# A change to a kernel

A Trainium2 kernel in Tile. Each change is traced through the code before it is run; then its result is given, and at the end why.

## The reference

~~~python
import jax, jax.numpy as jnp
from jax import lax
import numpy as np
D_MODEL = 1024
BATCH = 1
SEQ = 512
DEPTH = 1
CHUNK = 64
D_CONV = 512
CONV_WIDTH = 31
N_HEADS = 8
HEAD_DIM = 64
D_ATTN = N_HEADS * HEAD_DIM
D_MIX = D_CONV + D_ATTN
Q_BLOCK = 128
D_FF = 2816
EPS = 1e-6
N_IN = 2 * D_CONV + 3 * D_ATTN + N_HEADS
kernel_name = "hybrid_conv_fox_macaron_block"
def rms_norm(x, g):
    xf = x.astype(jnp.float32)
    y = xf * lax.rsqrt(jnp.mean(xf * xf, axis=-1, keepdims=True) + EPS)
    return (y * g.astype(jnp.float32)).astype(x.dtype)
def layer_norm(x, g, b):
    xf = x.astype(jnp.float32)
    mu = jnp.mean(xf, axis=-1, keepdims=True)
    xc = xf - mu
    y = xc * lax.rsqrt(jnp.mean(xc * xc, axis=-1, keepdims=True) + EPS)
    return (y * g.astype(jnp.float32) + b.astype(jnp.float32)).astype(x.dtype)
def swiglu_ffn(h, w13, w2):
    gate, up = jnp.split(h @ w13, 2, axis=-1)
    return (jax.nn.silu(gate) * up) @ w2
def conv_module(a, g, conv_w, conv_b, ln_g, ln_b):
    u = a * jax.nn.sigmoid(g)
    u_pad = jnp.pad(u, ((0, 0), (CONV_WIDTH - 1, 0), (0, 0)))
    y = lax.conv_general_dilated(
        u_pad, conv_w[:, None, :].astype(u.dtype), window_strides=(1,), padding="VALID",
        dimension_numbers=("NWC", "WIO", "NWC"), feature_group_count=D_CONV)
    y = y + conv_b.astype(y.dtype)
    y = layer_norm(y, ln_g, ln_b)
    return jax.nn.silu(y)
def forgetting_attention(q, k, v, f_logit):
    seq = q.shape[1]
    log_f = jax.nn.log_sigmoid(f_logit.astype(jnp.float32))
    cum = jnp.cumsum(log_f, axis=1).transpose(0, 2, 1)
    scale = HEAD_DIM ** -0.5
    outs = []
    for i in range(seq // Q_BLOCK):
        q0, q1 = i * Q_BLOCK, (i + 1) * Q_BLOCK
        qb, kb, vb = q[:, q0:q1], k[:, :q1], v[:, :q1]
        s = jnp.einsum("bqhd,bkhd->bhqk", qb, kb, preferred_element_type=jnp.float32) * scale
        s = s + cum[:, :, q0:q1, None] - cum[:, :, None, :q1]
        qpos = jnp.arange(q0, q1)
        kpos = jnp.arange(q1)
        s = jnp.where(kpos[None, :] <= qpos[:, None], s, -jnp.inf)
        p = jax.nn.softmax(s, axis=-1)
        outs.append(jnp.einsum("bhqk,bkhd->bqhd", p.astype(vb.dtype), vb))
    return jnp.concatenate(outs, axis=1)
def setup_inputs(seed: int = 0) -> dict:
    key = jax.random.key(seed)
    ks = jax.random.split(key, 24)
    f32 = jnp.float32
    def nrm(k, shape, scale):
        return jax.random.normal(k, shape, f32) * scale
    def gain(k, shape):
        return 1.0 + 0.05 * jax.random.normal(k, shape, f32)
    L = DEPTH
    return {
        "x": jax.random.normal(ks[0], (BATCH, SEQ, D_MODEL), f32),
        "ffn1_norm": gain(ks[1], (L, D_MODEL)),
        "ffn1_w13": nrm(ks[2], (L, D_MODEL, 2 * D_FF), D_MODEL ** -0.5),
        "ffn1_w2": nrm(ks[3], (L, D_FF, D_MODEL), D_FF ** -0.5),
        "mix_norm": gain(ks[4], (L, D_MODEL)),
        "w_in": nrm(ks[5], (L, D_MODEL, N_IN), D_MODEL ** -0.5),
        "conv_w": nrm(ks[6], (L, CONV_WIDTH, D_CONV), CONV_WIDTH ** -0.5),
        "conv_b": nrm(ks[7], (L, D_CONV), 0.02),
        "conv_ln_g": gain(ks[8], (L, D_CONV)),
        "conv_ln_b": nrm(ks[9], (L, D_CONV), 0.02),
        "forget_b": jax.random.uniform(ks[10], (L, N_HEADS), f32, minval=1.0, maxval=4.0),
        "out_norm_conv": gain(ks[11], (L, D_CONV)),
        "out_norm_attn": gain(ks[12], (L, D_ATTN)),
        "w_out": nrm(ks[13], (L, D_MIX, D_MODEL), D_MIX ** -0.5),
        "ffn2_norm": gain(ks[14], (L, D_MODEL)),
        "ffn2_w13": nrm(ks[15], (L, D_MODEL, 2 * D_FF), D_MODEL ** -0.5),
        "ffn2_w2": nrm(ks[16], (L, D_FF, D_MODEL), D_FF ** -0.5),
        "final_norm": gain(ks[17], (D_MODEL,)),
    }
def reference(x, ffn1_norm, ffn1_w13, ffn1_w2, mix_norm, w_in, conv_w, conv_b, conv_ln_g,
              conv_ln_b, forget_b, out_norm_conv, out_norm_attn, w_out, ffn2_norm, ffn2_w13,
              ffn2_w2, final_norm):
    bsz, seq, _ = x.shape
    splits = [D_CONV, 2 * D_CONV, 2 * D_CONV + D_ATTN, 2 * D_CONV + 2 * D_ATTN,
              2 * D_CONV + 3 * D_ATTN]
    for l in range(DEPTH):
        x = x + 0.5 * swiglu_ffn(rms_norm(x, ffn1_norm[l]), ffn1_w13[l], ffn1_w2[l])
        h = rms_norm(x, mix_norm[l])
        proj = h @ w_in[l]
        a, g, q, k, v, fl = jnp.split(proj, splits, axis=-1)
        y_conv = conv_module(a, g, conv_w[l], conv_b[l], conv_ln_g[l], conv_ln_b[l])
        heads = (bsz, seq, N_HEADS, HEAD_DIM)
        y_attn = forgetting_attention(q.reshape(heads), k.reshape(heads), v.reshape(heads),
                                      fl + forget_b[l].astype(fl.dtype))
        y_attn = y_attn.reshape(bsz, seq, D_ATTN)
        y = jnp.concatenate([rms_norm(y_conv, out_norm_conv[l]),
                             rms_norm(y_attn, out_norm_attn[l])], axis=-1)
        x = x + y @ w_out[l]
        x = x + 0.5 * swiglu_ffn(rms_norm(x, ffn2_norm[l]), ffn2_w13[l], ffn2_w2[l])
    return rms_norm(x, final_norm)
_drawn_inputs = setup_inputs
def setup_inputs(seed=0):
    import zlib
    import numpy as np
    out = dict(_drawn_inputs(seed))
    spreads = {}
    factors = {'conv_b': 2.867, 'conv_ln_b': 5.665, 'ffn2_norm': 3.948}
    for name, (base, spread) in spreads.items():
        noise = np.random.default_rng([zlib.crc32(name.encode()), seed]).standard_normal(out[name].shape)
        drawn = base * np.exp(spread * noise) if base else spread * noise
        out[name] = __import__('jax').numpy.asarray(drawn.astype(out[name].dtype))
    for name, factor in factors.items():
        out[name] = (out[name] * factor).astype(out[name].dtype)
    return out
~~~

## The kernel

This version passes the check below. Parts that the changes do not touch are left out, as marked.

~~~python
from contextlib import ExitStack, contextmanager
import numpy as np
import concourse.bass as bass
import concourse.tile as tile
from concourse import mybir
from concourse._compat import with_exitstack
F32 = mybir.dt.float32
F32R = mybir.dt.float32r
BF16 = mybir.dt.bfloat16
AF = mybir.ActivationFunctionType
ALU = mybir.AluOpType
AX = mybir.AxisListType
P = 128
T = 512
D = 1024
KD = D // P
FF = 2816
NJ = FF // P
HALF = NJ // 2
DC = 512
NC = DC // P
TAPS = 31
H = 8
HD = 64
NT = T // P
VC = 260
EPS = 1e-6
BIG = 1e30
ORDER = "c0 c1 c2 c3 v a0 a1 n a2 a3 w0 w1 w2 w3"
EARLY = 2
PIECE = 2
WARM = 10
DVE_CONV = (1, 3)
STACK = (2, 3)
STORES = {1: 0, 4: 2, 7: 5}
LOADS, SPLITS, MISC, PT = 3, 2, 1, 1
BUFS = {"ew": 3, "sm": 4, "sq": 2, "pT": 4}
SEM = 0.15
COPY, ACT = 0.05, 0.07
PENALTY = 40.0
URGENT_IN, URGENT_STATS, URGENT_V, URGENT_LF, URGENT_LN, URGENT_END = 20.0, 200.0, 200.0, 200.0, 200.0, 200.0
URGENT_Q, URGENT_OUT, URGENT = 3.0, 3.0, 50.0
G_FFN1, G_MIX, G_FFN2, G_FINAL, G_OC, G_OA, G_LNG, G_LNB, G_CB = 0, 8, 16, 24, 32, 36, 40, 44, 48
G_CW = 52
G_FB = G_CW + NC * TAPS
N_G = G_FB + H
def f32(ap):
    return ap.bitcast(F32)
class View:
    _bytes = np.empty(0, np.uint8)
    def __init__(self, buf, steps, at):
        self.buf, self.steps, self.at = buf, steps, at
    def __getitem__(self, key):
        return View(self.buf, self.steps + [lambda ap: ap[key]], self.at[key])
    def bitcast(self, dt):
        return View(self.buf, self.steps + [lambda ap: ap.bitcast(dt)], self.at)
    def spread(self, n):
        return View(self.buf, self.steps + [lambda ap: ap.to_broadcast([n, T])], self.at)
    def ap(self):
        if self.buf.tile is None:
            self.buf.tile = self.buf.make()
        ap = self.buf.tile[:]
        for step in self.steps:
            ap = step(ap)
        return ap
    def region(self):
        row = self.buf.row
        p0, f0 = divmod(self.at.__array_interface__["data"][0] - self.buf.base, row)
        p1, f1 = p0 + self.at.shape[0], f0 + 1
        for n, st in zip(self.at.shape[1:], self.at.strides[1:]):
            f1 += (n - 1) * st
        return p0, p1, f0, f1
    @property
    def n(self):
        return self.at[0].size
class Buf:
    def __init__(self, make, dt, slots):
        self.make, self.dt, self.slots, self.tile = make, dt, slots, None
        self.uses, self.left = [], 0
class Slots:
    def __init__(self, n):
        self.free, self.queue = [0.0] * n, []
class Op:
    def __init__(self, engine):
        self.engine, self.emits, self.cost, self.table = engine, [], 0.0, None
        self.before, self.after, self.bufs = {}, [], []
        self.rank, self.waits, self.start, self.end, self.follows = 0.0, 0, 0.0, None, None
class Plan:
    SEM, SAME = SEM, {"V": 0.13, "S": 0.1, "G": 0.13, "PE": 0.0, "Q": 0.0}
    SWITCH = 1.3
    def __init__(self, tc):
        self.tc, self.ops, self.tags, self.joined, self.urgency = tc, [], {}, None, 0.0
    def tile(self, pool, shape, dt, tag, name, bufs=1):
        slots = self.tags.setdefault((id(pool), tag), Slots(bufs))
        buf = Buf(lambda: pool.tile(shape, dt, tag=tag, name=name, bufs=bufs), dt, slots)
        slots.queue.append(buf)
        size = int(np.prod(shape))
        if View._bytes.size < size:
            View._bytes = np.empty(size, np.uint8)
        at = View._bytes[:size].reshape(shape)
        buf.base, buf.row = at.__array_interface__["data"][0], size // shape[0]
        buf.keep = at
        return View(buf, [], at)
    def engine(self, name, target):
        return Engine(self, name, target)
    @contextmanager
    def urgent(self, by):
        before, self.urgency = self.urgency, by if self.urgency == 0.0 else self.urgency
        yield
        self.urgency = before
    def join(self, engine, follows=None):
        self.joined = None
        if engine is not None:
            self.joined = Op(engine)
            self.joined.follows = follows
        return self.joined
    def record(self, engine, target, method, args, kwargs):
        op = self.joined
        if op is None:
            op = Op(engine)
        if not op.emits:
            self.ops.append(op)
            op.rank = op.urgent = self.urgency
        out = kwargs.get("out", args[0] if args else None)
        writes = [out, kwargs.get("accum_out")]
        if method == "tensor_tensor_reduce":
            writes.append(args[-1])
        writes = [w for w in writes if isinstance(w, View)]
        reads = [v for v in list(args) + list(kwargs.values())
                 if isinstance(v, View) and not any(v is w for w in writes)]
        for views, is_write in ((reads, False), (writes, True)):
            for v in views:
                p0, p1, f0, f1 = v.region()
                kept = []
                for use in v.buf.uses:
                    o, w, a0, a1, b0, b1 = use
                    if (is_write or w) and a0 < p1 and p0 < a1 and b0 < f1 and f0 < b1:
                        if o is not op:
                            op.before[id(o)] = o
                        if is_write and p0 <= a0 and a1 <= p1 and f0 <= b0 and b1 <= f1:
                            continue
                    kept.append(use)
                kept.append((op, is_write, p0, p1, f0, f1))
                v.buf.uses = kept
                if v.buf not in op.bufs:
                    op.bufs.append(v.buf)
        cost, table = self.price(engine, method, args, kwargs, out)
        op.cost += cost
        op.table = table or op.table
        def emit():
            real = [a.ap() if isinstance(a, View) else a for a in args]
            kw = {k: a.ap() if isinstance(a, View) else a for k, a in kwargs.items()}
            ins = getattr(target, method)(*real, **kw)
            self.tc.stamp_issue_order_token(ins.ins, engine)
        op.emits.append(emit)
    def price(self, engine, method, args, kwargs, out):
        n = out.n if isinstance(out, View) else 512
        if engine == "PE":
            dt = args[1].buf.dt
            passes = 4 if dt == F32 and method == "matmul" else 2 if dt == F32 else 1
            part = args[1].at[0].size / P if method == "matmul" else 1
            return 0.003 + n * passes / 2400.0 * max(part, 0.25), None
# ... lines 163 to 177 left out
    def schedule(self):
        ops = self.ops
        for i, op in enumerate(ops):
            op.index = i
            for o in op.before.values():
                o.after.append(op)
            op.waits = len(op.before)
            for b in op.bufs:
                b.left += 1
# ... lines 187 to 194 left out
        ready = {e: [] for e in engines}
        table = None
        held = set()
        for op in ops:
            if not op.waits:
                ready[op.engine].append(op)
        order = []
        def earliest(op):
# ... lines 203 to 208 left out
            for b in op.bufs:
                if id(b) not in held:
                    if b.slots.queue[0] is not b or not b.slots.free:
                        return None
                    t = max(t, min(b.slots.free))
            return t
        while len(order) < len(ops):
            best = None
            for e in engines:
                pick = None
                for op in ready[e]:
                    t = earliest(op)
                    if t is None:
                        continue
                    t = max(t, clock[e])
                    rank = op.rank
                    if op.table is not None and op.table != table:
                        rank -= PENALTY
                    key = (t, -rank, op.index)
                    if pick is None or key < pick[0]:
                        pick = (key, t, op)
                if pick and (best is None or pick[1] < best[1]):
                    best = pick
            _, t, op = best
            e = op.engine
            ready[e].remove(op)
            cost = op.cost
            if op.table is not None and op.table != table:
                table = op.table
                cost += self.SWITCH
            op.start, op.end = t, t + cost
            clock[e] = op.end
            order.append(op)
            for b in op.bufs:
                if id(b) not in held:
                    held.add(id(b))
                    b.slots.queue.pop(0)
                    b.slots.free.remove(min(b.slots.free))
                b.left -= 1
                if b.left == 0:
                    b.slots.free.append(max(u[0].end for u in b.uses if u[0].end is not None) + self.SEM)
            for o in op.after:
                o.waits -= 1
                if o.waits == 0:
                    ready[o.engine].append(o)
        return order
    def run(self):
        order = self.schedule()
        for op in order:
            for emit in op.emits:
                emit()
class Engine:
    def __init__(self, plan, name, target):
        self.plan, self.name, self.target = plan, name, target
    def __getattr__(self, method):
        return lambda *args, **kwargs: self.plan.record(self.name, self.target, method, args, kwargs)
@with_exitstack
def block_kernel(ctx: ExitStack, tc, x_d, w13a, w2a, wag, wvf, wqk, wo, w13b, w2b, par_d, out_d):
    nc = tc.nc
    plan = Plan(tc)
    V, S, PE = plan.engine("V", nc.vector), plan.engine("S", nc.scalar), plan.engine("PE", nc.tensor)
    G, Q = plan.engine("G", nc.gpsimd), plan.engine("Q", nc.sync)
    sb = ctx.enter_context(tc.tile_pool(name="sb", bufs=1))
    pp = ctx.enter_context(tc.tile_pool(name="pp", bufs=1, space=bass.MemoryType.PSUM))
    dr = ctx.enter_context(tc.tile_pool(name="dr", bufs=1, space=bass.MemoryType.DRAM))
    def tile_(shape, tag, name, bufs=1, dt=F32):
        return plan.tile(sb, shape, dt, tag, name, bufs)
    def bank(tag, name, bufs=1):
        return plan.tile(pp, [P, T], F32, tag, name, bufs)
    def product_bank(name):
        return bank("mm", name, 3)
    def slot(n, name, dt=F32):
        return tile_([P, T], f"r{n}", name, 1, dt)
    par = tile_([P, N_G], "par", "par")
    with plan.urgent(6000.0):
        Q.dma_start(out=par, in_=par_d)
    x_all = tile_([P, KD, T], "x", "x")
    xs = [x_all[:, k] for k in range(KD)]
    ones = tile_([P, P], "ones", "ones")
    G.memset(ones, 1.0)
    warm = bank("cv", "warm")
    for i in range(WARM):
        PE.matmul(warm[:, :P], ones, ones, start=True, stop=True)
    mean = tile_([P, 32], "mean", "mean")
    G.memset(mean, 1.0 / DC)
    eps = tile_([P, 1], "eps", "eps")
    G.memset(eps, EPS)
    scrap = tile_([P, 1], "scrap", "scrap")
    with plan.urgent(6000.0):
        S.activation(scrap, eps, AF.Sqrt)
    ident = tile_([P, P], "ident", "ident")
    G.affine_select(out=ident, in_=ones, pattern=[[-1, P]], compare_op=ALU.is_equal, fill=0.0,
                    base=0, channel_multiplier=1)
    ident16 = tile_([P, P], "ident16", "ident16", 1, BF16)
    G.affine_select(out=ident16, in_=ones, pattern=[[-1, P]], compare_op=ALU.is_equal, fill=0.0,
                    base=0, channel_multiplier=1)
    sel = tile_([P, NT, P], "sel", "sel")
    G.memset(sel, 0.0)
    mask16 = tile_([P, P], "mask16", "mask16", 1, BF16)
    G.affine_select(out=mask16, in_=sel[:, 0], pattern=[[-1, P]], compare_op=ALU.is_ge, fill=BIG,
                    base=0, channel_multiplier=1)
    for g in range(NT):
        G.memset(sel[32 * g:32 * g + 1, g], 1.0)
    units = []
    for w13, w2 in ((w13a, w2a), (w13b, w2b)):
        for half in range(2):
            units += [(w13, NJ * half + i, KD, P) for i in range(NJ)]
            units += [(w2, KD * half + i, HALF, P) for i in range(KD)]
        if w13 is w13a:
            for piece in ORDER.split():
                n = int(piece[1:] or 0)
                units += {"c": [(wag, 2 * n, KD, P), (wag, 2 * n + 1, KD, P)],
                          "v": [(wvf, i, KD // 2, VC) for i in range(4)],
                          "a": [(wqk, 2 * n, KD, P), (wqk, 2 * n + 1, KD, P)],
                          "n": [], "w": [(wo, 2 * n, KD, P), (wo, 2 * n + 1, KD, P)]}[piece[0]]
    taken = [0]
    def unit():
        i = taken[0]
        taken[0] += 1
        src, idx, k, c = units[i]
        raw = tile_([P, k, c], "raw", f"raw{i}", LOADS)
        hi = tile_([P, k, c], "whi", f"whi{i}", SPLITS, F32R)
        lo = tile_([P, k, c], "wlo", f"wlo{i}", SPLITS, F32R)
        load_and_split(i, raw, hi, lo, 0, k)
        return hi, lo
    def load_and_split(i, raw, hi, lo, a, b):
        src, _, k, _ = units[i]
        Q.dma_start(out=raw[:, a:b], in_=src[units[i][1]].rearrange("p (k c) -> p k c", k=k)[:, a:b])
        S.copy(hi[:, a:b], raw[:, a:b])
        V.tensor_sub(lo[:, a:b], raw[:, a:b], f32(hi[:, a:b]))
    xh = [tile_([P, T], f"xh{k}", f"xh{k}", 1, F32R) for k in range(KD)]
    xl = [tile_([P, T], f"xl{k}", f"xl{k}", 1, F32R) for k in range(KD)]
    def split(hi, lo, src, gain):
        S.activation(hi, src, AF.Copy, scale=gain)
        V.scalar_tensor_tensor(lo, src, gain, f32(hi), ALU.mult, ALU.subtract)
    def split_x(k, g):
        split(xh[k], xl[k], xs[k], par[:, g + k:g + k + 1])
    class Stats:
        def __init__(self, name, n, tag="sq", tokens=T, place=("misc", MISC)):
            self.name, self.n, self.i, self.tag = name, n, 0, tag
            self.acc, self.parts = None, []
            self.w, self.place = tokens // NT, place
        def square(self, src, engine=S):
            sq = tile_([P, T], self.tag, f"sq_{self.name}{self.i}", BUFS[self.tag])[:, :NT * self.w]
            with plan.urgent(URGENT_STATS):
                if engine is S:
                    S.activation(sq, src, AF.Square)
                else:
                    engine.tensor_tensor(sq, src, src, ALU.mult)
            self.i += 1
            return sq
        def add(self, src, engine=V):
            if self.acc is None:
                self.acc = tile_([P, T], "ssq", f"ssq_{self.name}", 2)
                S.activation(self.acc, src, AF.Square)
            else:
                sq = self.square(src)
                with plan.urgent(URGENT_STATS):
                    engine.tensor_add(self.acc, self.acc, sq)
        def sum(self, piece, last, weight=None):
            w = self.w
            if not self.parts:
                self.ps = bank(self.place[0], f"ssq_{self.name}", self.place[1])
            self.parts.append(piece)
            with plan.urgent(URGENT_STATS):
                plan.join("PE")
                for g in range(NT):
                    PE.matmul(self.ps[32 * g:32 * (g + 1), :w], (ones if weight is None else weight)[:, :32],
                              piece[:, g * w:(g + 1) * w], start=len(self.parts) == 1, stop=last)
                plan.join(None)
        def spread(self, c):
            w = self.w
            pb = bank(self.place[0], f"rb_{self.name}", self.place[1])[:, :NT * w]
            plan.join("PE")
            for g in range(NT):
                PE.matmul(pb[:, g * w:(g + 1) * w], sel[:, g], c, start=True, stop=True)
            plan.join(None)
            return pb
        def rstd(self, keep=True):
            if self.acc is not None:
                self.sum(self.acc, True)
            w = self.w
            with plan.urgent(URGENT_STATS):
                c = self.compact = tile_([P, P], "rc", f"rc_{self.name}", 2)[:, :w]
                S.activation(c, self.ps[:, :w], AF.Sqrt, bias=eps, scale=1.0 / self.n)
                V.reciprocal(c, c)
                pb = self.spread(c)
                if not keep:
                    return pb
                r = tile_([P, T], "rstd", f"rstd_{self.name}", 2)
                S.copy(r, pb)
            return r
    stream = []
    def in_turn(step):
        for o in stream:
            step.before[id(o)] = o
    def product(ps, w, ah, al):
        hi, lo = w
        n = len(ah)
        first = None
        for k in range(n):
            step = plan.join("PE", first)
            if first is None:
                first = step
                if taken[0] > 3 or ready == []:
                    in_turn(step)
            PE.matmul(ps, hi[:, k], ah[k], start=k == 0, stop=False)
            PE.matmul(ps, hi[:, k], al[k], start=False, stop=False)
            PE.matmul(ps, lo[:, k], ah[k], start=False, stop=k == n - 1)
            plan.join(None)
        stream[:] = [step]
    def ffn(name, stats, g_next):
        rstd = None
        nstats = None
        for half in range(2):
            ah, al = [], []
            for j in range(HALF):
                pg, pu = (bank("s", f"{name}{n}{half}_{j}", 2) if name == "f1" and half == 0 and j == 1
                          else product_bank(f"{name}{n}{half}_{j}") for n in "gu")
                product(pg, unit(), xh, xl)
                if rstd is None:
                    rstd = stats.rstd()
                gn, un = (tile_([P, T], "ew", f"{name}{n}{half}_{j}", BUFS["ew"]) for n in ("gn", "un"))
                V.tensor_mul(gn, pg, rstd)
                S.activation(gn, gn, AF.Silu)
                product(pu, unit(), xh, xl)
                V.tensor_mul(un, pu, rstd)
                V.tensor_mul(un, un, gn)
                h = slot(2 * j, f"{name}ah{half}_{j}", F32R)
                l = slot(2 * j + 1, f"{name}al{half}_{j}", F32R)
                S.copy(h, un)
                V.tensor_sub(l, un, f32(h))
                ah.append(h)
                al.append(l)
            if half == 1:
                nstats = Stats(f"{name}n", D)
            for d in range(KD if half == 0 or g_next is not None else KD - 2):
                po = product_bank(f"{name}o{half}_{d}")
                product(po, unit(), ah, al)
                V.scalar_tensor_tensor(xs[d], po, 0.5, xs[d], ALU.mult, ALU.add)
                if half == 1:
                    if g_next is not None:
                        split_x(d, g_next)
                    if d < KD - 1:
                        nstats.add(xs[d])
                    else:
                        nstats.sum(nstats.square(xs[d]), False)
        if g_next is not None:
            return nstats
        acc = nstats.acc
        S.activation(scrap, acc[:, 0:1], AF.Sqrt)
        ws = [unit(), unit()]
        for part in range(2):
            ts = slice(part * (T // 2), (part + 1) * (T // 2))
            st = Stats(f"out{part}", D, tokens=T // 2, place=(("misc", MISC), ("s", 2))[part])
            st.sum(acc[:, ts], False)
            for d, w in ((KD - 2, ws[0]), (KD - 1, ws[1])):
                po = product_bank(f"{name}o{d}_{part}")[:, :T // 2]
                product(po, w, [a[:, ts] for a in ah], [a[:, ts] for a in al])
                with plan.urgent(URGENT_END):
                    V.scalar_tensor_tensor(xs[d][:, ts], po, 0.5, xs[d][:, ts], ALU.mult, ALU.add)
                    st.sum(st.square(xs[d][:, ts]), d == KD - 1)
            with plan.urgent(URGENT_END):
                r = st.rstd(False)
                for k in range(KD):
                    V.scalar_tensor_tensor(xs[k][:, ts], xs[k][:, ts], par[:, G_FINAL + k:G_FINAL + k + 1],
                                           r, ALU.mult, ALU.mult)
                    if k in STORES:
                        a = STORES[k]
                        Q.dma_start(out=out_d[:, a:k + 1, ts], in_=x_all[:, a:k + 1, ts])
    st = Stats("in", D)
    early = []
    for i in range(EARLY):
        early.append([tile_([P, KD, P], "raw", f"raw{i}", LOADS)]
                     + [tile_([P, KD, P], f"w{n}", f"w{n}{i}", SPLITS, F32R) for n in ("hi", "lo")])
    for k in range(KD):
        if k % PIECE == 0:
            for i in range(EARLY):
                with plan.urgent(5000.0 - 100 * k - 10 * i):
                    load_and_split(i, *early[i], k, k + PIECE)
        with plan.urgent(4950.0 - 100 * k):
            Q.dma_start(out=xs[k], in_=x_d[:, k, :])
            at_split = len(plan.ops)
            split_x(k, G_FFN1)
    ready = [e[1:] for e in early]
    raw = tile_([P, KD, P], "raw", f"raw{EARLY}", LOADS)
    w = tile_([P, 2, KD, P], "vt", f"w{EARLY}", 1, F32R)
    load_and_split(EARLY, raw, w[:, 0], w[:, 1], 0, KD)
    ready.append([w[:, 0], w[:, 1]])
    taken[0] = EARLY + 1
    last_split = plan.ops[at_split]
    for k in range(KD):
        first = len(plan.ops)
        with plan.urgent(URGENT_IN):
            st.add(xs[k])
        plan.ops[first].before[id(last_split)] = last_split
    later_unit = unit
    def unit():
        return ready.pop(0) if ready else later_unit()
    st = ffn("f1", st, G_MIX)
    one = slot(20, "one")
    G.memset(one, 1.0)
    conv = {}
    mix = {}
    def conv_tile(i):
        pg, pa = product_bank(f"pg{i}"), product_bank(f"pa{i}")
        product(pg, unit(), xh, xl)
        if not mix:
            mix["rstd"] = st.rstd()
        rstd = mix["rstd"]
        gn, an = tile_([P, T], "ew", f"gn{i}", BUFS["ew"]), tile_([P, T], "ew", f"an{i}", BUFS["ew"])
        V.tensor_mul(gn, pg, rstd)
        S.activation(gn, gn, AF.Sigmoid)
        product(pa, unit(), xh, xl)
        V.tensor_mul(an, pa, rstd)
        u = tile_([P, TAPS - 1 + T], f"u{i}", f"u{i}")
        G.memset(u[:, :TAPS - 1], 0.0)
        V.tensor_mul(u[:, TAPS - 1:], an, gn)
        acc = slot(16 + i, f"acc{i}")
        a = bank("cv", f"conv{i}") if i in DVE_CONV else acc
        for j in range(TAPS):
            w = par[:, G_CW + i * TAPS + j:G_CW + i * TAPS + j + 1]
            bias = par[:, G_CB + i:G_CB + i + 1]
            if i in DVE_CONV and j == 0:
                V.tensor_scalar(a, u[:, 0:T], w, bias, ALU.mult, ALU.add)
            elif i in DVE_CONV:
                V.scalar_tensor_tensor(a, u[:, j:j + T], w, a, ALU.mult, ALU.add)
            elif j == 0:
                S.activation(a, u[:, 0:T], AF.Identity, scale=w, bias=bias)
            else:
                t = tile_([P, T], "tap", f"tap{i}_{j}", 2)
                S.activation(t, u[:, j:j + T], AF.Copy, scale=w)
                G.tensor_add(a, a, t)
        if a is not acc:
            S.copy(acc, a)
        plan.urgency = 0.0
        conv[i] = acc
    vt = tile_([P, NT, H * HD], "vt", "vt")
    zf = tile_([P, NT, H], "zf", "zf")
    cum = []
    def values():
        plan.urgency = URGENT_V
        pr = bank("misc", "pr", MISC)
        PE.transpose(pr[:, :P], st.compact, ident)
        rcol = tile_([P, NT], "rcol", "rcol")
        V.tensor_copy(rcol, pr[:, 0:P:32])
        plan.urgency = 0.0
        for c in range(2):
            pv = [product_bank(f"pv{c}_{t}") if t < 2 else bank("s", f"pv{c}_{t}", 2) for t in range(NT)]
            for kh in range(2):
                hi, lo = unit()
                for t in range(NT):
                    ts_ = slice(t * P, (t + 1) * P)
                    o = pv[t][:, :VC]
                    head = None
                    for k in range(KD // 2):
                        kk = kh * (KD // 2) + k
                        step = plan.join("PE", head)
                        if head is None:
                            head = step
                            in_turn(step)
                        PE.matmul(o, xh[kk][:, ts_], hi[:, k], start=kk == 0, stop=False)
                        PE.matmul(o, xh[kk][:, ts_], lo[:, k], start=False, stop=False)
                        PE.matmul(o, xl[kk][:, ts_], hi[:, k], start=False, stop=kk == KD - 1)
                        plan.join(None)
                    stream[:] = [step]
            plan.urgency = URGENT_V
            for t in range(NT):
                rc = rcol[:, t:t + 1]
                S.activation(vt[:, t, 4 * HD * c:4 * HD * (c + 1)], pv[t][:, :4 * HD], AF.Copy, scale=rc)
                V.scalar_tensor_tensor(zf[:, t, 4 * c:4 * c + 4], pv[t][:, 4 * HD:VC], rc,
                                       par[:, G_FB + 4 * c:G_FB + 4 * c + 4], ALU.mult, ALU.add)
            plan.urgency = 0.0
        plan.urgency = URGENT_LF
        lf, e1, e2, e3 = (tile_([P, NT, H], n, n) for n in ("lf", "e1", "e2", "e3"))
        ps = plan.tile(pp, [P, 16, NT, H], F32, "pt", "e", PT)
        p1, p2, p3, p4 = (ps[:, n] for n in range(4))
        V.scalar_tensor_tensor(e1, zf, -1.0, zf, ALU.mult, ALU.min)
        S.activation(p1, e1, AF.Exp)
        plan.join("V")
        V.tensor_scalar(p2, p1, 2.0, None, ALU.add)
        V.reciprocal(e2, p2)
        V.tensor_mul(p3, p1, e2)
        V.tensor_mul(e1, p1, e2)
        V.tensor_mul(p4, p3, e1)
        V.tensor_scalar(e3, p4, 1.0 / 17.0, None, ALU.mult)
        for n in (15, 13, 11, 9, 7, 5, 3):
            V.scalar_tensor_tensor(e3, e3, 1.0 / n, p4, ALU.add, ALU.mult)
        V.scalar_tensor_tensor(e3, e3, 1.0, p3, ALU.add, ALU.mult)
        V.tensor_scalar(p2, zf, 0.0, None, ALU.min)
        V.scalar_tensor_tensor(lf, e3, -2.0, p2, ALU.mult, ALU.add)
        plan.join(None)
        for g in range(2):
            lfs = tile_([P, NT, P], "ew", f"lfs{g}", BUFS["ew"])
            G.memset(lfs, 0.0)
            V.tensor_copy(lfs[:, :, 0::32], lf[:, :, 4 * g:4 * g + 4])
            pc = bank("misc", f"pc{g}", MISC)
            plan.join("PE")
            for t in range(NT):
# ... lines 608 to 611 left out
            rows = plan.tile(dr, [4, T], F32, f"cum{g}", f"cumd{g}")
# ... lines 613 to 615 left out
        plan.urgency = 0.0
    yh, yl = [None] * 8, [None] * 8
    attn_stats = Stats("attn", DC, "sm")
    def attention(i):
        rstd = mix["rstd"]
        plan.urgency = URGENT_Q
        ps = product_bank(f"pq{i}")
# ... lines 623 to 627 left out
            qn = tile_([P, T], "ew", f"qn{i}", BUFS["ew"])
# ... lines 629 to 638 left out
        ps = product_bank(f"pk{i}")
# ... lines 640 to 653 left out
        plan.urgency = URGENT
        ck = []
        for b in range(2):
            h = 2 * i + b
            ck.append(tile_([P, T], "ck", f"ck{h}", 2))
            with plan.urgent(500.0):
                Q.dma_start(out=ck[b], in_=cum[h // 4][h % 4:h % 4 + 1, :].spread(P))
        po = bank("misc", f"po{i}", MISC) if i == 0 else bank("cv", f"po{i}")
        for q in range(NT):
            L = (q + 1) * P
# ... lines 664 to 674 left out
                s = tile_([P, T], "sm", f"sm{h}_{q}", BUFS["sm"])[:, :L]
# ... lines 676 to 686 left out
                pT.append(tile_([P, T], "pT", f"pT{h}_{q}", BUFS["pT"])[:, :L])
# ... lines 688 to 702 left out
        plan.urgency = 0.0
# ... lines 704 to 715 left out
        stats = Stats("conv", DC)
# ... lines 717 to 724 left out
    def w_out(part, d, w, r):
        ps = product_bank(f"wo{part}{d}")
        product(ps, [o[:, 4 * (d % 2):4 * (d % 2) + 4] for o in w], yh[4 * part:4 * part + 4],
                yl[4 * part:4 * part + 4])
        plan.urgency = URGENT_OUT
        t = tile_([P, T], "ew", f"t{part}{d}", BUFS["ew"])
        V.tensor_mul(t, ps, r)
        V.tensor_add(xs[d], xs[d], t)
        plan.urgency = 0.0
        if part == 1:
            split_x(d, G_FFN2)
            st2.sum(st2.square(xs[d]), d == KD - 1)
    st2 = Stats("f2in", D)
    for piece in ORDER.split():
# ... lines 739 to 759 left out
def kernel(x, ffn1_norm, ffn1_w13, ffn1_w2, mix_norm, w_in, conv_w, conv_b, conv_ln_g, conv_ln_b,
# ... lines 761 to 765 left out
    def feat(v):
        return np.asarray(v).reshape(-1, P).T
    def columns(w, k=KD):
        return c(w.reshape(k, P, -1, P).transpose(2, 1, 0, 3)).reshape(-1, P, k * P)
    def up(w):
        return columns(np.asarray(w)[0].reshape(D, 2, NJ, P).transpose(0, 2, 1, 3).reshape(D, -1))
    def down(w):
        w = np.asarray(w)[0].reshape(2, HALF * P, D)
        return c(np.concatenate([columns(w[0], HALF), columns(w[1], HALF)], 0))
    wi = np.asarray(w_in)[0]
    def pairs(a, b):
        return columns(np.stack([wi[:, a:a + 512].reshape(D, 4, P), wi[:, b:b + 512].reshape(D, 4, P)],
                                2).reshape(D, -1))
# ... lines 779 to 794 left out
    args = [nc.dram_tensor(n, a.shape, mybir.dt.from_np(a.dtype), kind="ExternalInput").ap()
            for n, a in arrays.items()]
    args.append(nc.dram_tensor("out_d", (P, KD, T), F32, kind="ExternalOutput").ap())
# ... lines 798 to 803 left out
~~~

## The check

Each version is built for the chip and then run in the instruction-level simulator with its race detector on. The run must end, and the outputs must be finite and agree with the reference within bounds. A version can fail by a data race, a semaphore race, a deadlock, NaN or inf, wrong values, a read of memory that it has not written, or a refusal by the build. The simulator fills memory that was never written with NaN and refuses most reads of bytes that still belong to an earlier tile. Tile gives a tile its slot at its first write; tiles of one tag take their slots in the order in which the code first writes them, while other ready work may be reordered; a deadlock over slots is found when the kernel is built.

## Change 1, to the kernel above

~~~diff
--- before.py
+++ after.py
@@ -17,6 +17,8 @@
 FF = 2816
 NJ = FF // P
 HALF = NJ // 2
+GROUPS = (tuple(range(8)), tuple(range(11, 19)), (8, 9, 10, 19, 20, 21))
+TH = T // 2
 DC = 512
 NC = DC // P
 TAPS = 31
@@ -39,7 +41,7 @@
 COPY, ACT = 0.05, 0.07
 PENALTY = 40.0
 URGENT_IN, URGENT_STATS, URGENT_V, URGENT_LF, URGENT_LN, URGENT_END = 20.0, 200.0, 200.0, 200.0, 200.0, 200.0
-URGENT_Q, URGENT_OUT, URGENT = 3.0, 3.0, 50.0
+URGENT_Q, URGENT_OUT, URGENT, URGENT_X = 3.0, 3.0, 50.0, 50.0
 G_FFN1, G_MIX, G_FFN2, G_FINAL, G_OC, G_OA, G_LNG, G_LNB, G_CB = 0, 8, 16, 24, 32, 36, 40, 44, 48
 G_CW = 52
 G_FB = G_CW + NC * TAPS
@@ -54,6 +56,12 @@
         return View(self.buf, self.steps + [lambda ap: ap[key]], self.at[key])
     def bitcast(self, dt):
         return View(self.buf, self.steps + [lambda ap: ap.bitcast(dt)], self.at)
+    def split2(self):
+        return View(self.buf, self.steps + [lambda ap: ap.rearrange("p (a b) -> p a b", a=2)],
+                    self.at.reshape(self.at.shape[0], 2, -1))
+    def over(self, n):
+        return View(self.buf, self.steps + [lambda ap: ap.unsqueeze(1).to_broadcast([P, n, ap.shape[-1]])],
+                    self.at)
     def spread(self, n):
         return View(self.buf, self.steps + [lambda ap: ap.to_broadcast([n, T])], self.at)
     def ap(self):
@@ -311,31 +319,52 @@
         G.memset(sel[32 * g:32 * g + 1, g], 1.0)
     units = []
     for w13, w2 in ((w13a, w2a), (w13b, w2b)):
-        for half in range(2):
-            units += [(w13, NJ * half + i, KD, P) for i in range(NJ)]
-            units += [(w2, KD * half + i, HALF, P) for i in range(KD)]
+        ups = [[([(w13, 2 * j + n, 0, KD)], P) for j in js for n in range(2)] for js in GROUPS]
+        for g, js in enumerate(GROUPS):
+            units += ups[g][2 if g else 0:] + (ups[g + 1][:2] if g + 1 < len(GROUPS) else [])
+            for d in range(KD):
+                pieces = []
+                for j in js:
+                    half, k = divmod(j, HALF)
+                    if pieces and pieces[-1][1] == KD * half + d and pieces[-1][3] == k:
+                        pieces[-1][3] = k + 1
+                    else:
+                        pieces.append([w2, KD * half + d, k, k + 1])
+                units.append((pieces, P))
         if w13 is w13a:
             for piece in ORDER.split():
                 n = int(piece[1:] or 0)
-                units += {"c": [(wag, 2 * n, KD, P), (wag, 2 * n + 1, KD, P)],
-                          "v": [(wvf, i, KD // 2, VC) for i in range(4)],
-                          "a": [(wqk, 2 * n, KD, P), (wqk, 2 * n + 1, KD, P)],
-                          "n": [], "w": [(wo, 2 * n, KD, P), (wo, 2 * n + 1, KD, P)]}[piece[0]]
+                units += {"c": [([(wag, 2 * n + i, 0, KD)], P) for i in range(2)],
+                          "v": [([(wvf, i, 0, KD // 2)], VC) for i in range(4)],
+                          "a": [([(wqk, 2 * n + i, 0, KD)], P) for i in range(2)],
+                          "n": [], "w": [([(wo, 2 * n + i, 0, KD)], P) for i in range(2)]}[piece[0]]
     taken = [0]
-    def unit():
+    def load(pieces, c, raw, a=0):
+        for src, idx, k0, k1 in pieces:
+            Q.dma_start(out=raw[:, a:a + k1 - k0],
+                        in_=src[idx].rearrange("p (k c) -> p k c", c=c)[:, k0:k1])
+            a += k1 - k0
+    def raw_unit():
         i = taken[0]
         taken[0] += 1
-        src, idx, k, c = units[i]
-        raw = tile_([P, k, c], "raw", f"raw{i}", LOADS)
-        hi = tile_([P, k, c], "whi", f"whi{i}", SPLITS, F32R)
-        lo = tile_([P, k, c], "wlo", f"wlo{i}", SPLITS, F32R)
-        load_and_split(i, raw, hi, lo, 0, k)
+        pieces, c = units[i]
+        raw = tile_([P, sum(p[3] - p[2] for p in pieces), c], "raw", f"raw{i}", LOADS)
+        load(pieces, c, raw)
+        return raw
+    def cast(hi, lo, raw):
+        S.copy(hi, raw)
+        V.tensor_sub(lo, raw, f32(hi))
         return hi, lo
+    def unit(raw=None):
+        raw = raw or raw_unit()
+        shape, n = list(raw.at.shape), taken[0]
+        hi = tile_(shape, "whi", f"whi{n}", SPLITS, F32R)
+        lo = tile_(shape, "wlo", f"wlo{n}", SPLITS, F32R)
+        return cast(hi, lo, raw)
     def load_and_split(i, raw, hi, lo, a, b):
-        src, _, k, _ = units[i]
-        Q.dma_start(out=raw[:, a:b], in_=src[units[i][1]].rearrange("p (k c) -> p k c", k=k)[:, a:b])
-        S.copy(hi[:, a:b], raw[:, a:b])
-        V.tensor_sub(lo[:, a:b], raw[:, a:b], f32(hi[:, a:b]))
+        (src, idx, _, _), = units[i][0]
+        load([(src, idx, a, b)], P, raw, a)
+        cast(hi[:, a:b], lo[:, a:b], raw[:, a:b])
     xh = [tile_([P, T], f"xh{k}", f"xh{k}", 1, F32R) for k in range(KD)]
     xl = [tile_([P, T], f"xl{k}", f"xl{k}", 1, F32R) for k in range(KD)]
     def split(hi, lo, src, gain):
@@ -417,42 +446,129 @@
             PE.matmul(ps, lo[:, k], ah[k], start=False, stop=k == n - 1)
             plan.join(None)
         stream[:] = [step]
+    t1, t2 = slice(0, TH), slice(TH, T)
+    def blocks(name, u, place):
+        u1, u2 = u[:, 0], u[:, 1]
+        b11 = place("b11")
+        b2 = place("h2"), place("l2")
+        b1 = cast(b11[:, t1], b11[:, t2], u1[:, t1])
+        cast(*b2, u2)
+        r13, r24 = (tile_([P, T], "pT", f"{name}{n}", BUFS["pT"]) for n in ("r13", "r24"))
+        V.tensor_sub(r13[:, t1], u1[:, t2], u1[:, t1])
+        V.tensor_sub(r13[:, t2], u2[:, t2], u1[:, t2])
+        V.tensor_sub(r24[:, t1], u2[:, t2], r13[:, t1])
+        V.tensor_sub(r24[:, t2], u2[:, t1], r24[:, t1])
+        b13 = cast(place("h13"), place("l13"), r13)
+        b24 = cast(place("h24"), place("l24"), r24)
+        return {"B11": b1, "B21": [b[:, t1] for b in b2], "B22": [b[:, t2] for b in b2],
+                "T1": [b[:, t1] for b in b13], "T3": [b[:, t2] for b in b13],
+                "T2": [b[:, t1] for b in b24], "T4": [b[:, t2] for b in b24]}
+    def seven(name, d, hidden):
+        n = len(hidden)
+        top, low = raw_unit(), raw_unit()
+        a11, a12, a21, a22 = top[:, 0::2], top[:, 1::2], low[:, 0::2], low[:, 1::2]
+        whole = unit(top)
+        w = {"A11": [o[:, 0::2] for o in whole], "A12": [o[:, 1::2] for o in whole]}
+        shape = [P, n, P]
+        def form(what, tag, raw):
+            t = (tile_([P, 2, n, P], tag, f"{name}{what}{d}", 1, F32R) if what == "A22" else
+                 None)
+            h, l = (t[:, 0], t[:, 1]) if t is not None else \
+                (tile_(shape, tag[m], f"{name}{what}{m}{d}", 1, F32R) for m in range(2))
+            w[what] = cast(h, l, raw)
+        s1, s2, s3, s4 = (tile_(shape, "sm", f"{name}S{m}{d}", BUFS["sm"]) for m in range(4))
+        G.tensor_add(s1, a21, a22)
+        V.tensor_sub(s2, s1, a11)
+        form("S2", ("q00", "u0"), s2)
+        G.tensor_sub(s3, a11, a21)
+        form("S3", ("q01", "u1"), s3)
+        form("S1", ("q10", "u2"), s1)
+        V.tensor_sub(s4, a12, s2)
+        form("A22", "vt", a22)
+        form("S4", ("q11", "u3"), s4)
+        def seventh(ps, a, b):
+            parts = [h[b] for h in hidden]
+            product(ps, w[a], [p[0] for p in parts], [p[1] for p in parts])
+        p1, p6 = (bank("s", f"{name}{m}{d}", 2)[:, t1] for m in ("p1", "p6"))
+        p24, p73, p5 = (product_bank(f"{name}{m}{d}") for m in ("p24", "p73", "p5"))
+        x1, x2 = x_all[:, d:d + 2, t1], x_all[:, d:d + 2, t2]
+        sums = tile_([P, T], "ew", f"{name}u12{d}", BUFS["ew"])
+        u3 = tile_([P, TH], "u3", f"{name}u3{d}", 1)
+        seventh(p1, "A11", "B11")
+        with plan.urgent(URGENT_X):
+            S.copy(sums[:, t1], p1)
+        seventh(p24[:, t1], "A12", "B21")
+        seventh(p6, "S2", "T2")
+        with plan.urgent(URGENT_X):
+            V.tensor_add(sums[:, t2], p6, sums[:, t1])
+        seventh(p73[:, t1], "S3", "T3")
+        seventh(p5[:, t1], "S1", "T1")
+        with plan.urgent(URGENT_X):
+            V.tensor_add(u3, p5[:, t1], sums[:, t2])
+            V.scalar_tensor_tensor(x1, sums.split2(), 0.5, x1, ALU.mult, ALU.add)
+            V.scalar_tensor_tensor(x2, u3.over(2), 0.5, x2, ALU.mult, ALU.add)
+            V.scalar_tensor_tensor(x1[:, 1], p73[:, t1], 0.5, x1[:, 1], ALU.mult, ALU.add)
+        seventh(p24[:, t2], "A22", "T4")
+        with plan.urgent(URGENT_X):
+            V.scalar_tensor_tensor(x1[:, 0], p24[:, t1], 0.5, x1[:, 0], ALU.mult, ALU.add)
+            V.scalar_tensor_tensor(x1[:, 1], p24[:, t2], -0.5, x1[:, 1], ALU.mult, ALU.add)
+        seventh(p73[:, t2], "S4", "B22")
+        with plan.urgent(URGENT_X):
+            V.scalar_tensor_tensor(x2[:, 1], p73[:, t1], 0.5, x2[:, 1], ALU.mult, ALU.add)
+            V.scalar_tensor_tensor(x2[:, 0], p73[:, t2], 0.5, x2[:, 0], ALU.mult, ALU.add)
     def ffn(name, stats, g_next):
-        rstd = None
-        nstats = None
-        for half in range(2):
-            ah, al = [], []
-            for j in range(HALF):
-                pg, pu = (bank("s", f"{name}{n}{half}_{j}", 2) if name == "f1" and half == 0 and j == 1
-                          else product_bank(f"{name}{n}{half}_{j}") for n in "gu")
-                product(pg, unit(), xh, xl)
-                if rstd is None:
-                    rstd = stats.rstd()
-                gn, un = (tile_([P, T], "ew", f"{name}{n}{half}_{j}", BUFS["ew"]) for n in ("gn", "un"))
-                V.tensor_mul(gn, pg, rstd)
-                S.activation(gn, gn, AF.Silu)
-                product(pu, unit(), xh, xl)
-                V.tensor_mul(un, pu, rstd)
-                V.tensor_mul(un, un, gn)
-                h = slot(2 * j, f"{name}ah{half}_{j}", F32R)
-                l = slot(2 * j + 1, f"{name}al{half}_{j}", F32R)
-                S.copy(h, un)
-                V.tensor_sub(l, un, f32(h))
-                ah.append(h)
-                al.append(l)
-            if half == 1:
-                nstats = Stats(f"{name}n", D)
-            for d in range(KD if half == 0 or g_next is not None else KD - 2):
-                po = product_bank(f"{name}o{half}_{d}")
-                product(po, unit(), ah, al)
-                V.scalar_tensor_tensor(xs[d], po, 0.5, xs[d], ALU.mult, ALU.add)
-                if half == 1:
-                    if g_next is not None:
-                        split_x(d, g_next)
-                    if d < KD - 1:
-                        nstats.add(xs[d])
-                    else:
-                        nstats.sum(nstats.square(xs[d]), False)
+        state = {"rstd": None}
+        def hidden_tile(j, out):
+            pg, pu = (bank("s", f"{name}{n}{j}", 2) if name == "f1" and j == 1
+                      else product_bank(f"{name}{n}{j}") for n in "gu")
+            product(pg, unit(), xh, xl)
+            if state["rstd"] is None:
+                state["rstd"] = stats.rstd()
+            gn, un = (tile_([P, T], "ew", f"{name}{n}{j}", BUFS["ew"]) for n in ("gn", "un"))
+            V.tensor_mul(gn, pg, state["rstd"])
+            S.activation(gn, gn, AF.Silu)
+            product(pu, unit(), xh, xl)
+            V.tensor_mul(un, pu, state["rstd"])
+            V.tensor_mul(out, un, gn)
+        for g, js in enumerate(GROUPS):
+            last = g == len(GROUPS) - 1
+            used = [0]
+            def place(what):
+                i = used[0]
+                used[0] += 1
+                if i < 22:
+                    return slot(i, f"{name}{g}{what}{i}", F32R)
+                return tile_([P, T], ("tap", "k", "ck")[i % 3], f"{name}{g}{what}{i}", 2, F32R)
+            if g == 0:
+                u = tile_([P, 2, T], "uu", f"{name}u{js[0]}", 2)
+                hidden_tile(js[0], u[:, 0])
+            hidden = []
+            for i, j in enumerate(js):
+                if i:
+                    if i % 2 == 0:
+                        u = tile_([P, 2, T], "uu", f"{name}u{j}", 2)
+                    hidden_tile(j, u[:, i % 2])
+                if last:
+                    hidden.append(cast(place("ah"), place("al"), u[:, i % 2]))
+                elif i % 2:
+                    hidden.append(blocks(f"{name}{j}", u, place))
+            if not last:
+                u = tile_([P, 2, T], "uu", f"{name}u{GROUPS[g + 1][0]}", 2)
+                hidden_tile(GROUPS[g + 1][0], u[:, 0])
+                for d in range(0, KD, 2):
+                    seven(name, d, hidden)
+        nstats = Stats(f"{name}n", D)
+        ah, al = ([h[n] for h in hidden] for n in range(2))
+        for d in range(KD if g_next is not None else KD - 2):
+            po = product_bank(f"{name}o{d}")
+            product(po, unit(), ah, al)
+            V.scalar_tensor_tensor(xs[d], po, 0.5, xs[d], ALU.mult, ALU.add)
+            if g_next is not None:
+                split_x(d, g_next)
+            if d < KD - 1:
+                nstats.add(xs[d])
+            else:
+                nstats.sum(nstats.square(xs[d]), False)
         if g_next is not None:
             return nstats
         acc = nstats.acc
@@ -503,8 +619,8 @@
             st.add(xs[k])
         plan.ops[first].before[id(last_split)] = last_split
     later_unit = unit
-    def unit():
-        return ready.pop(0) if ready else later_unit()
+    def unit(raw=None):
+        return ready.pop(0) if ready else later_unit(raw)
     st = ffn("f1", st, G_MIX)
     one = slot(20, "one")
     G.memset(one, 1.0)
~~~

### Trace

1. Hunks, in order.
- `GROUPS` splits the 22 hidden tiles 8/8/6; `TH` = 256; `URGENT_X` is added.
- `View.split2` and `View.over` add a reshape and a step-0 broadcast.
- `units` is rebuilt as piece lists; `load`, `raw_unit`, `cast` and `unit(raw)` touch tags `raw`, `whi`, `wlo`.
- `blocks` forms B/T operands in tags `pT`, `r0`–`r21`, `tap`, `k`, `ck`.
- `seven` forms A/S operands (tags `sm`, `q00`–`q11`, `u0`–`u3`, `vt`) and runs seven products into banks `s` and `mm`, updating `x_all`.
- `ffn` loops over groups with a new tag `uu`; the wrapper `unit` passes `raw` on.

2. Does the unit list match consumption? Group 0 lists 16 up units, 2 look-ahead units (j=11), then 8 down units. `ffn` takes 16, 2, then four `seven` calls of 2 raw units each. Group 1 lists 14+2+8; group 2 lists 10+8, taken by five hidden tiles and six or eight outputs plus `ws`. Pieces: group 0 is `w2[d]`, k 0–8; group 1 has j=11 → half 1, k 0–8 of `w2[8+d]`; group 2 gives `[d,8,11]` and `[8+d,8,11]`, six chunks in the order of `js`. With `c=128` a w2 row has 11 chunks, so the indices are in bounds. Units 0–2 have a single piece, which the unpacking in `load_and_split` needs.

3. `place`: each `blocks` call takes 7 tiles, four calls take 28. Indices 0–21 are `r` slots; 22–27 give `k, ck, tap, k, ck, tap`, two per tag against `bufs=2`. Group 1's blocks wait for group 0's last `seven` (d=6), whose banks, `ew` tile and weight tiles all come earlier in their queues, so that wait ends. `uu` holds at most two live tiles, u6 and the look-ahead u11, then u11 and u13. The attention lines that define tags `k` and `q00`–`q11`, and parts of `price`, `earliest` and `schedule`, are left out.

4. Tag `u3` is used twice in one `seven`: `form("S4", ("q11", "u3"), s4)` creates the low half of S4 there, and `u3 = tile_([P, TH], "u3", ..., 1)` follows in the same single slot. Is that a slot cycle? `V.tensor_add(u3, p5[:, t1], sums[:, t2])` has to wait until `seventh(p73[:, t2], "S4", "B22")` has finished. That product needs the previous product (`in_turn`), S4, B22 and bank `p73`, already held. `p24`, `p73`, `p5` fill the three `mm` slots and `p1`, `p6` the two `s` slots, so no further bank is requested. Nothing in that chain reads `u3`. `earliest` returns None for the add until the slot is free, and instructions are emitted in plan order. The next S4 waits on `u3`'s one reader, the `x2` update. The chain is acyclic; the cost is delay only.

5. `raw` (3 slots): `top` is freed after the cast, `s2`, `s3`, `s4`; `low` after `s1`, `s3` and the A22 cast. The four `sm` tiles fit four slots and are first written s1…s4, in creation order. A22 in `vt` is 2·4·128·4 = 4096 B within 8192 B and follows the early `w2` tile in the queue.

6. Space. `raw`, `whi`, `wlo` shrink from 11·128·4 = 5632 B to 4·260·4 = 4160 B over 7 slots, −10304 B. `uu` adds 2·4096 = 8192 B. S tiles are 2048 B, under the 2168 B of `u0`–`u3`. On the printed tags SBUF use falls; the PSUM tags are unchanged.

7. Legality. `G.tensor_add(s1, a21, a22)` and `G.tensor_sub` read strided SBUF views only. Each new VectorE instruction has at most one PSUM input (`p6`, `p5`, `p73`, `p24`), the limit given in the Trainium skill, "PSUM — Partial Sum Buffer". `u3.over(2)` puts the step 0 on a free dim, leaving dim 0 as partitions. Each B/T half is written by `cast` before the products read it: `b11[:, t1]` high, `b11[:, t2]` low.

8. Two groups in one bank. `p24[:, t1]` and `p24[:, t2]` both begin with `start=True`. The same PSUM page states that such a start clears the bits of the whole bank but not the data, so interleaving would corrupt the first sum. `in_turn(step)` places the first step of each product after the last step of the previous one, and the TensorE matmuls complete in program order, so the t1 group is finished before t2 starts. Later reads of t1 see intact data. VectorE reads of one half against TensorE writes of the other are in one tile, and Tile serialises same-bank pairs within a tile.

9. Plan dependencies. The region of `x1` is a bounding range that also spans `x2[:, 0]`. A use dropped as covered first becomes a `before` edge of the covering write, so the order is kept transitively.

10. Algebra of the operands. With `tensor_sub(out, a, b)` = a − b, as in `lo = raw − hi`: B11 = u1[t1], B12 = u1[t2], B21 = u2[t1], B22 = u2[t2]. T1 = B12 − B11, T3 = B22 − B12, T2 = B22 − T1. `V.tensor_sub(r24[:, t2], u2[:, t1], r24[:, t1])` gives T4 = B21 − T2. S1 = A21 + A22, S2 = S1 − A11, S3 = A11 − A21, S4 = A12 − S2.

11. Accumulation, before the factor 0.5, with U2 = P1 + P6.
- `x1[:, 0]`: P1 + P2 = A11·B11 + A12·B21, as required.
- `x2[:, 0]`: U2 + P5 + P3. P6 + P3 + P5 = S2(B22 − T1) + (A12 − S2)B22 + S1·T1 = A12·B22 + A11·T1; adding P1 gives A11·B12 + A12·B22, correct.
- `x2[:, 1]`: U2 + P5 + P7 = A11·B12 + S2·B22 + (A11 − A21)(B22 − B12) = A21·B12 + A22·B22, correct.
- `x1[:, 1]`: U2 + P7, then `scalar_tensor_tensor(x1[:, 1], p24[:, t2], -0.5, ...)` subtracts A22·T4.

12. Is the sign of that last term right? Take A22 = 1 and the other A blocks 0: S1 = S2 = 1, S3 = 0, so U2 + P7 = T2. The target is B21. The code gives T2 − (B21 − T2) = 2·T2 − B21. The sign is turned twice, once in the operand order of T4 and once in −0.5. The error added to x is A22·(T2 − B21), a sum over 512 hidden features of four-term combinations, comparable to the FFN output itself. It lands on odd feature tiles 1, 3, 5, 7, tokens 0–255, in groups 0 and 1 of both FFNs. It is finite and spreads through the mixer and the norms.

13. Remainder. Group 2 uses plain `cast` into `r0`–`r11`; in `ffn`, `split_x` overwrites `xh`/`xl` only there, behind tracked reads by the up products. The removed loop held no explicit waits.

14. Weighing. The slot sharing on `u3`, the riskiest scheduling change, closes in step 4, and the bank sharing in step 8. A build refusal over the left-out `k` or `q` tags cannot be shown from the printed lines. The sign fault of step 12 is certain on every schedule. The forecast is a build and run that end with finite outputs outside the bounds.

Verdict before the run: it gives wrong values (chance of passing: 3 in 100).

### Result

The version gave wrong values.

~~~text
output 0 (1, 512, 1024): relative error 8.447e-01 (under 2e-2 is asked for); farthest at (0, 245, 676): 4.101197719573975 for -3.2203738689422607
~~~

## Trying a fix

Step 12 found this fault. The worst element, token 245 and feature 676 of output 0, lies in feature tile 5 and the first token half, where `x1[:, 1]` takes `p24[:, t2]` with `-0.5`. The repair has to supply one sign; correcting the factor leaves T4 and its product untouched.

~~~diff
--- before.py
+++ after.py
@@ -512,5 +512,5 @@
         with plan.urgent(URGENT_X):
             V.scalar_tensor_tensor(x1[:, 0], p24[:, t1], 0.5, x1[:, 0], ALU.mult, ALU.add)
-            V.scalar_tensor_tensor(x1[:, 1], p24[:, t2], -0.5, x1[:, 1], ALU.mult, ALU.add)
+            V.scalar_tensor_tensor(x1[:, 1], p24[:, t2], 0.5, x1[:, 1], ALU.mult, ALU.add)
         seventh(p73[:, t2], "S4", "B22")
         with plan.urgent(URGENT_X):
~~~

U2 + P7 equals A21·B11 + A22·T2, and adding A22·(B21 − T2) leaves A21·B11 + A22·B21, the required block. The other three blocks already come out right. Only a constant changes, so plan costs, order, slots and space stay as in the run that ended. The remaining risk is a second value fault in the omitted lines or extra rounding from the seven-product form, and both look small against the 2e-2 bound. Chance of passing: 94 in 100.

The patched version passed the check.

The run confirms that the changed sign alone brings output 0 within bounds, so the other three blocks and the shared banks and slots hold on the simulated schedule; the patched version was not run on a chip. The patch cures the fault and gives up nothing: all seven products stay. Swapping the operands of `V.tensor_sub(r24[:, t2], u2[:, t1], r24[:, t1])` with `-0.5` kept would mend it as well.

## Why change 1 failed

The rule comes from the algebra of the code: a difference that is formed in one operand order must enter the sum with the matching sign. T4 is formed as B21 − T2, so A22·T4 has to be added. Before the change `ffn` formed no block differences: each product `po` was added to its own output tile with the factor 0.5, as in `V.scalar_tensor_tensor(xs[d], po, 0.5, xs[d], ALU.mult, ALU.add)`.

The error is the kernel's own arithmetic, so a chip would also give wrong values (not run).

The trace in hindsight. Step 12 decided it, on the operand order of step 10. The runs bear both out.

The failing run built, ended and gave finite values. That settles the `u3` slot sharing of step 4 and the doubt of step 14 about a build refusal over tags `k` and `q00`–`q11`. The patched version keeps two products each in `p24` and `p73` and passes, and that settles the bank sharing of step 8, for the schedule that was run.

Steps 3 and 6 rested on left-out definitions of those tags, and step 4 partly on left-out lines of `earliest` and `schedule`. Step 10 inferred the operand order of `tensor_sub` from `lo = raw − hi`. The trace named no second fault, and none showed.

To carry over. When a matrix product is rewritten as a block scheme that forms sums and differences, such as this seven-product one, expand each output block from the code's actual subtraction order and accumulation scalars. Setting each block of A to 1 in turn, with the rest 0, exposes a sign applied twice; here only A22 does, because T4 enters through A22 alone.
